# A change to a kernel

A Trainium2 kernel in Tile. Each change is traced through the code before it is run; then its result is given, and at the end why.

## The inputs

From the reference program:

~~~python
D_MODEL = 2048
BATCH = 1
SEQ = 512
DEPTH = 1
GRID_W = 64
CTX_LEN = 256
EPS = 1e-6
N_MOD = 6
RW_HEAD_DIM = 64
RW_WIDTH = D_MODEL // 2
RW_HEADS = RW_WIDTH // RW_HEAD_DIM
DECAY_LORA = 64
AAA_LORA = 64
GATE_LORA = 160
LNX_EPS = 64e-5
RW_STATE_COLS = 2 * RW_WIDTH + 2 * DECAY_LORA + 2 * AAA_LORA
RW_COLS = RW_STATE_COLS + RW_WIDTH + GATE_LORA
RET_WIDTH = D_MODEL - RW_WIDTH
RET_HEADS = 8
RET_HEAD_DIM = RET_WIDTH // RET_HEADS
RET_CHUNK = 128
ROPE_BASE = 10000.0
RET_STATE_COLS = 2 * RET_WIDTH
RET_COLS = 4 * RET_WIDTH
P_IN = RW_COLS + RET_COLS
D_MIX = RW_WIDTH + RET_WIDTH
D_FF = 5632
kernel_name = 'hybrid_rwkv7_retention_convglu_dit'
_first_inputs = setup_inputs
~~~

The reference program's inputs, by name, type and shape:

~~~text
x: float32 [1, 512, 2048]
c: float32 [1, 2048]
ctx: float32 [1, 256, 2048]
c_ctx: float32 [2048]
w_ada: float32 [1, 2048, 12288]
b_ada: float32 [1, 12288]
norm_pre_mix: float32 [1, 2048]
norm_post_mix: float32 [1, 2048]
norm_pre_ffn: float32 [1, 2048]
norm_post_ffn: float32 [1, 2048]
w_in: float32 [1, 2048, 7584]
rw_conv: float32 [1, 3, 3488]
rw_w0: float32 [1, 2, 1024]
rw_w_up: float32 [1, 2, 64, 1024]
rw_a0: float32 [1, 2, 1024]
rw_a_up: float32 [1, 2, 64, 1024]
rw_g_up: float32 [1, 160, 1024]
rw_k_k: float32 [1, 1024]
rw_k_a: float32 [1, 1024]
rw_r_k: float32 [1, 16, 64]
rw_lnx_w: float32 [1, 1024]
rw_lnx_b: float32 [1, 1024]
w_out: float32 [1, 2048, 2048]
ffn_w_gate: float32 [1, 2048, 5632]
ffn_w_up: float32 [1, 2048, 5632]
ffn_conv: float32 [1, 3, 3, 5632]
ffn_conv_b: float32 [1, 5632]
ffn_w_down: float32 [1, 5632, 2048]
~~~

## The kernel

This version passes the check below. Parts that the changes do not touch are left out, as marked.

~~~python
import math
from contextlib import ExitStack
import numpy as np
import concourse.bass as bass
from concourse import mybir
F32 = mybir.dt.float32
F32R = mybir.dt.float32r
AF = mybir.ActivationFunctionType
ALU = mybir.AluOpType
PSUM = bass.MemoryType.PSUM
DRAM = bass.MemoryType.DRAM
D = 2048
KT = D // 128
L = 512
LC = 256
NP = 8
NH = 8
NF = 44
NQ = 4
FQ = NF // NQ
CDEC = math.exp(-0.5)
T_WD, T_AD, T_K, T_V, T_R, T_G0, T_RK, T_RV, T_RQ, T_RG = 16, 17, 0, 8, 18, 26, 27, 35, 43, 51
PK_K, PK_A, PR_K, PLNW, PLNB, PW0, PA0, PNPRE, PNPOST, PFPRE, PFPOST, PCONV, PFCB, PFCW, PBADA = range(15)
PLEN = [NP, NP, NP, NP, NP, 2 * NP, 2 * NP, KT, KT, KT, KT, 28 * 3, NF, NF * 9, 96]
POFF = np.concatenate([[0], np.cumsum(PLEN)]).tolist()
NPAR = POFF[-1]
class Obj:
    pass
def flat(ap):
    return ap.rearrange("p s t -> p (s t)")
class Kernel:
    def __init__(self, tc, a, out):
        self.tc, self.nc, self.a, self.out = tc, tc.nc, a, out
        self.es = ExitStack()
    def pool(self, es, name, bufs=1, **kw):
        return es.enter_context(self.tc.tile_pool(name=name, bufs=bufs, **kw))
    def bank(self):
        return self.ps_rw.tile([128, 512], F32, name="bank")
    def gbank(self):
        return self.ps_g.tile([128, 512], F32, name="gbank")
    def cbank(self):
        return self.ps_c.tile([128, 512], F32, name="cbank" if self.ps_c is not self.ps_rw else "bank")
    def t2(self):
        return self.work.tile([128, 520], F32, name="t2", bufs=10)
    def t4(self):
        return self.work.tile([128, 1024], F32, name="t4", bufs=3)
    def t1(self):
        return self.work.tile([128, 256], F32, name="t1", bufs=2)
    def sv(self):
        return self.work.tile([128, 2, 2, 128], F32, name="sv", bufs=3)
    def w(self):
        return self.work.tile([128, 256], F32, name="w", bufs=3)
    def half(self, src, pool, bufs):
        nc = self.nc
        n, m = src.shape[1:]
        raw = self.wp.tile([128, 8, 128], F32, name="raw", bufs=2)
        nc.sync.dma_start(raw[:, 0:n, 0:m], src)
        hi = pool.tile([128, 8, 128], F32R, name="whi", bufs=bufs)
        lo = pool.tile([128, 8, 128], F32R, name="wlo", bufs=bufs)
        nc.scalar.copy(hi[:, 0:n, 0:m], raw[:, 0:n, 0:m])
        nc.vector.tensor_tensor(lo[:, 0:n, 0:m], raw[:, 0:n, 0:m], hi[:, 0:n, 0:m].bitcast(F32), op=ALU.subtract)
        return hi[:, :, 0:m], lo[:, :, 0:m]
    def weights(self, src, nk):
        for k0 in range(0, nk, 8):
            n = min(8, nk - k0)
            hi, lo = self.half(src[:, k0:k0 + n], self.wp, 2)
            for k in range(n):
                yield k0 + k, hi[:, k], lo[:, k]
    def gemm(self, src, nk, xh, xl):
        m = src.shape[2]
        ps = self.gbank()
        n = xh(0).shape[1]
        o = ps[0:m, 0:n]
        for k, hi, lo in self.weights(src, nk):
            self.nc.tensor.matmul(o, hi, xh(k), start=(k == 0), stop=False)
            self.nc.tensor.matmul(o, hi, xl(k), start=False, stop=False)
            self.nc.tensor.matmul(o, lo, xh(k), start=False, stop=(k == nk - 1))
        return o
    def split(self, src, hi, lo, bias=None):
        nc = self.nc
        if bias is None:
            nc.scalar.copy(hi, src)
            nc.vector.tensor_tensor(lo, src, hi.bitcast(F32), op=ALU.subtract)
        else:
            nc.scalar.activation(hi, src, AF.Identity, bias=bias)
            nc.vector.scalar_tensor_tensor(lo, src, bias, hi.bitcast(F32), op0=ALU.add, op1=ALU.subtract)
    def par(self, i, n=None):
        return self.prm[:, POFF[i]:POFF[i + 1]]
    def run(self):
        nc, a = self.nc, self.a
        with ExitStack() as es:
            self.cp = self.pool(es, "const")
            self.wp = self.pool(es, "weights")
            self.dr = self.pool(es, "dram", space=DRAM)
            self.setup()
            with ExitStack() as es1:
                self.keep = self.pool(es1, "keep")
                self.lo = [[self.keep.tile([128, n], F32, name=f"{c}{n}") for c in ("tw", "ta")] for n in (LC, L)]
                with ExitStack() as es2:
                    self.ps_g = self.pool(es2, "ps_g", bufs=3, space=PSUM)
                    self.ps_rw = self.ps_c = self.pool(es2, "ps_rw", bufs=5, space=PSUM)
                    self.xp = self.pool(es2, "x_lat", side="right", reuse_waits="tile")
                    with ExitStack() as es3:
                        self.xc = self.pool(es3, "x_ctx", side="right", reuse_waits="tile")
                        with ExitStack() as es4:
                            self.sp = self.pool(es4, "start", side="right", reuse_waits="tile")
                            self.start()
                        self.rcon = self.pool(es1, "rw_const")
                        self.rw_setup()
                        self.context_proj()
                    with ExitStack() as es3:
                        self.work = self.pool(es3, "work_ctx", reuse_waits="tile")
                        self.bw = self.work
                        self.context()
                        self.latent_proj_ret()
                    with ExitStack() as es3:
                        self.rp = self.pool(es3, "ret", reuse_waits="tile")
                        self.latent_gate()
                        for h in range(NH):
                            self.retention(h)
                            self.latent_proj_rw(h)
                with ExitStack() as es2:
                    self.ps_c = self.pool(es2, "ps_c", bufs=4, space=PSUM)
                    self.ps_rw = self.pool(es2, "ps_p", bufs=4, space=PSUM)
                    self.work = self.pool(es2, "work", reuse_waits="tile")
                    bw = [self.pool(es2, f"batch{i}", reuse_waits="tile") for i in range(2)]
                    self.bw = bw[0]
                    B = self.latent(0)
                    for p in range(NP):
                        self.rw_chain(B)
                        old = B
                        if p + 1 < NP:
                            self.bw = bw[(p + 1) % 2]
                            B = self.latent(p + 1)
                        self.rw_out(old)
                        self.ada_rest(p)
            self.ps_g = self.pool(es, "ps_g2", bufs=5, space=PSUM)
            self.ps_rw = self.pool(es, "ps_rw2", bufs=3, space=PSUM)
            with ExitStack() as es1:
                self.fp = self.pool(es1, "ffn_h", reuse_waits="tile")
                with ExitStack() as es2:
                    self.mp = self.pool(es2, "mix", side="right", reuse_waits="tile")
                    self.mix_out()
                with ExitStack() as es2:
                    self.qp = self.pool(es2, "ffn", reuse_waits="tile")
                    self.ffn()
    def const(self, name, pool=None, dtype=F32):
        src = self.a[name]
        t = (pool or self.cp).tile(list(src.shape), dtype, name="c_" + name)
        self.nc.sync.dma_start(t, src)
        return t
    def setup(self):
        nc = self.nc
# ... lines 154 to 157 left out
        self.ones = self.cp.tile([128, 128], F32, name="ones")
        nc.vector.memset(self.ones, 1.0)
        self.eps = self.cp.tile([128, 1], F32, name="eps")
        nc.vector.memset(self.eps, 1e-6)
        self.sc = self.cp.tile([128, KT, 32], F32, name="sc")
        nc.vector.memset(self.sc, 0.0)
        nc.scalar.activation(self.sc[:, :, 0:2], self.cc, AF.Silu)
        self.s1 = self.cp.tile([128, KT, 2], F32, name="s1")
        self.sh1 = self.cp.tile([128, KT, 2], F32, name="sh1")
        self.mod = self.cp.tile([128, 4, KT], F32, name="mod")
        self.conv_w = self.par(PCONV).rearrange("p (t w) -> p t w", w=3)
        self.states = self.dr.tile([NP, 64, 2, 128], F32, name="states")
        self.kv_c = self.dr.tile([2, NP, 128, LC], F32, name="kv_c")
        self.kvr = self.dr.tile([3, NP, 128, L], F32, name="kvr")
        self.ret_s = self.dr.tile([NH, 128, 2, 128], F32, name="ret_s")
        self.ret_t = self.dr.tile([4, NH, 128, L], F32, name="ret_t")
        self.o_mix = self.dr.tile([KT, 128, L], F32, name="o_mix")
    def rw_setup(self):
# ... lines 176 to 179 left out
        self.smask = self.const("smask", P)
        self.cmask = self.const("cmask", P)
        self.rdec = self.const("rdec", P)
        self.k_k, self.k_a, self.r_k = self.par(PK_K), self.par(PK_A), self.par(PR_K)
        self.lnx_w, self.lnx_b = self.par(PLNW), self.par(PLNB)
        self.kah = P.tile([128, NP], F32, name="kah")
        self.kam = P.tile([128, NP], F32, name="kam")
        self.w0h = P.tile([128, 2, NP], F32, name="w0h")
        self.a0h = P.tile([128, 2, NP], F32, name="a0h")
        nc.vector.tensor_scalar(self.kah, self.k_a, 0.5, None, op0=ALU.mult)
        nc.vector.tensor_scalar(self.kam, self.k_a, -0.5, 1.0, op0=ALU.mult, op1=ALU.add)
        nc.vector.tensor_scalar(self.w0h.rearrange("p d n -> p (d n)"), self.par(PW0), 0.5, None, op0=ALU.mult)
        nc.vector.tensor_scalar(self.a0h.rearrange("p d n -> p (d n)"), self.par(PA0), 0.5, None, op0=ALU.mult)
        self.eps12 = P.tile([128, 1], F32, name="eps12")
        nc.vector.memset(self.eps12, 1e-12)
        self.epslnx = P.tile([128, 1], F32, name="epslnx")
        nc.vector.memset(self.epslnx, 64e-5)
        self.sg0 = P.tile([128, L], F32, name="sg0")
        self.sg1 = P.tile([32, L], F32, name="sg1")
    def ada_block(self, pool, src, tag="ada", bufs=3):
        nc = self.nc
        ps = self.bank()
        for k0 in range(0, KT, 4):
            w = pool.tile([128, 4, 256], F32, name=tag, bufs=bufs)
            nc.sync.dma_start(w, src[:, k0:k0 + 4])
            for k in range(4):
                kt = k0 + k
                q = kt % 4
                nc.tensor.matmul(ps[32 * q:32 * q + 32, 0:256], self.sc[:, kt], w[:, k], start=(kt < 4), stop=(kt >= KT - 4))
        t = pool.tile([128, 256], F32, name=tag + "_t", bufs=2)
        nc.scalar.copy(t, ps[:, 0:256])
        pt = self.bank()
        for i in range(2):
            nc.tensor.matmul(pt[:, 2 * i:2 * i + 2], t[:, 128 * i:128 * i + 128], self.sel, start=True, stop=True)
        return pt
    def rstd(self, pool, ss, n, width, name):
        nc = self.nc
        r = pool.tile([128, n], F32, name=name)
        nc.scalar.activation(r, ss, AF.Sqrt, scale=1.0 / width, bias=self.eps)
        nc.vector.reciprocal(r, r)
        return r
    def start(self):
        nc, a, sp = self.nc, self.a, self.sp
        xs, rs = [], []
        for pool, name, n, tag in ((self.xc, "ctxT", LC, "cl"), (self.xp, "xT", L, "xl")):
            ps = self.gbank()
            raw = []
            for k in range(KT):
                t = pool.tile([128, n], F32, name=f"{tag}r{k}", tag=f"{tag}{k}")
                nc.sync.dma_start(t, a[name][:, k])
                sq = sp.tile([128, L], F32, name="sq", bufs=2)[:, 0:n]
                nc.scalar.activation(sq, t, AF.Square)
                nc.tensor.matmul(ps[:, 0:n], self.ones, sq, start=(k == 0), stop=(k == KT - 1))
                raw.append(t)
            xs.append(raw)
            rs.append(self.rstd(sp, ps[:, 0:n], n, D, f"r{n}"))
        b = self.par(PBADA).rearrange("p (m k) -> p m k", m=6)
        npre = self.par(PNPRE)
        tiles = (T_WD, T_AD, T_K, T_V)
        pl = [self.gbank() for _ in range(3)] + [self.bank()]
        pc = [self.bank() for _ in range(2)]
        self.xh, self.xl, self.xch, self.xcl = [], [], [], []
        def mod(k):
            pt = self.ada_block(sp, a["ada1"][k], bufs=5)
            nc.vector.tensor_scalar(self.sh1[:, k], pt[:, 0:2], b[:, 0, k:k + 1], None, op0=ALU.add)
            t = sp.tile([128, 2], F32, name="sc1", bufs=2)
            nc.vector.tensor_scalar(t, pt[:, 2:4], b[:, 1, k:k + 1], 1.0, op0=ALU.add, op1=ALU.add)
            nc.vector.tensor_scalar(self.s1[:, k], t, npre[:, k:k + 1], None, op0=ALU.mult)
            for i, (pool, n, c, his, los) in enumerate(((self.xc, LC, "c", self.xch, self.xcl), (self.xp, L, "x", self.xh, self.xl))):
                y = sp.tile([128, L], F32, name="y", bufs=2)[:, 0:n]
                nc.vector.scalar_tensor_tensor(y, xs[i][k], self.s1[:, k, 1 - i:2 - i], rs[i], op0=ALU.mult, op1=ALU.mult)
                his.append(pool.tile([128, n], F32R, name=f"{c}h{k}"))
                los.append(pool.tile([128, n], F32R, name=f"{c}l{k}", tag=f"{c}l{k}"))
                self.split(y, his[k], los[k], bias=self.sh1[:, k, 1 - i:2 - i])
        mod(0)
        for k in range(KT):
            if k % 8 == 0:
                ws = []
                for i, tile in enumerate(tiles):
                    j = (k // 8) * len(tiles) + i
                    ws.append(self.half(a["w_in"][tile][:, k:k + 8], *((sp, 4) if j % 6 >= 2 else (self.wp, 2))))
            if k + 1 < KT:
                mod(k + 1)
            for i in range(len(tiles)):
                hi, lo = (w[:, k % 8] for w in ws[i])
                for o, xh, xl, first, last in ((pl[i], self.xh[k], self.xl[k], True, True),
                                               (pc[i // 2][:, LC * (i % 2):LC * (i % 2) + LC], self.xch[k], self.xcl[k], i % 2 == 0, i % 2 == 1)):
                    nc.tensor.matmul(o, hi, xh, start=(first and k == 0), stop=False)
                    nc.tensor.matmul(o, hi, xl, start=False, stop=False)
                    nc.tensor.matmul(o, lo, xh, start=False, stop=(last and k == KT - 1))
        for ctx in (True, False):
            for i in range(2):
                self.lora(ctx, i, pc[0][:, LC * i:LC * i + LC] if ctx else pl[i])
            for i in range(2):
                self.rw_store(ctx, i, 0, pc[1][:, LC * i:LC * i + LC] if ctx else pl[2 + i])
    def proj(self, tile, ctx):
        src = self.a["w_g1"] if tile is None else self.a["w_in"][tile]
        if ctx:
            return self.gemm(src, KT, lambda k: self.xch[k], lambda k: self.xcl[k])
        return self.gemm(src, KT, lambda k: self.xh[k], lambda k: self.xl[k])
    def conv3(self, ps, out, ci):
        nc = self.nc
        m, n = out.shape
        w = self.conv_w[0:m, ci]
        nc.scalar.activation(out, ps, AF.Copy, scale=w[:, 1:2])
        nc.vector.scalar_tensor_tensor(out[:, 1:n], ps[:, 0:n - 1], w[:, 0:1], out[:, 1:n], op0=ALU.mult, op1=ALU.add)
        nc.vector.scalar_tensor_tensor(out[:, 0:n - 1], ps[:, 1:n], w[:, 2:3], out[:, 0:n - 1], op0=ALU.mult, op1=ALU.add)
    def ev(self):
        return self.keep.tile([128, L], F32, name="ev", bufs=2)
    def lora(self, ctx, i, ps):
        nc = self.nc
        n = LC if ctx else L
        dst = self.lo[0 if ctx else 1][i]
        if i == 1:
            self.conv3(ps, dst, T_AD)
        else:
            t = self.ev()[:, 0:n]
            self.conv3(ps, t, T_WD)
            nc.scalar.activation(dst, t, AF.Tanh)
    def rw_store(self, ctx, i, p, ps):
        t = self.ev()[:, 0:(LC if ctx else L)]
        self.conv3(ps, t, (T_K, T_V, T_R)[i] + p)
        self.nc.sync.dma_start(self.kv_c[i, p] if ctx else self.kvr[i, p], t)
    def context_proj(self):
        for p in range(1, NP):
            for i in range(2):
                self.rw_store(True, i, p, self.proj((T_K, T_V)[i] + p, True))
        for h in range(NH):
            self.ret_context(h)
    def rw_load(self, ctx, i, groups):
        t = self.bw.tile([128, 8, 64], F32, name="kvr"[i])
        for s0, n, p in groups:
            self.nc.sync.dma_start(flat(t[:, s0:s0 + n]), self.kv_c[i, p] if ctx else self.kvr[i, p])
        return t
    def context(self):
        for b in range(NP // 2):
            B = Obj()
            B.groups = [(0, 4, 2 * b), (4, 4, 2 * b + 1)]
            B.r, B.first = None, True
            B.k, B.v = (self.rw_load(True, i, B.groups) for i in range(2))
            B.tw = lambda d, s0, n: self.lo[0][0][64 * d:64 * d + 64]
            B.ta = lambda d, s0, n: self.lo[0][1][64 * d:64 * d + 64]
            self.rw_prep(B)
            self.rw_chain(B)
    def latent_proj_ret(self):
        nc = self.nc
        for h in range(NH):
            for i, tile in enumerate((T_RK, T_RV, T_RQ, T_RG)):
                t = self.ev()
                nc.scalar.activation(t, self.proj(tile + h, False), AF.Silu if i == 3 else AF.Copy)
                nc.sync.dma_start(self.ret_t[i, h], t)
    def latent_gate(self):
        nc = self.nc
        for tile, m, ci, dst in ((T_G0, 128, T_G0, self.sg0), (None, 32, 27, self.sg1)):
            t = self.ev()[0:m]
            self.conv3(self.proj(tile, False), t, ci)
            nc.scalar.activation(dst, t, AF.Sigmoid)
    def latent_proj_rw(self, p):
        for i in range(3):
            if p or i == 2:
                self.rw_store(False, i, p, self.proj((T_K, T_V, T_R)[i] + p, False))
    def latent(self, p):
        B = Obj()
        B.groups = [(0, 8, p)]
        B.first = False
        B.k, B.v, B.r = (self.rw_load(False, i, B.groups) for i in range(3))
        B.tw = lambda d, s0, n: self.lo[1][0][64 * d:64 * d + 64]
        B.ta = lambda d, s0, n: self.lo[1][1][64 * d:64 * d + 64]
        self.rw_prep(B)
        return B
    def ret_context(self, h):
        nc = self.nc
# ... lines 352 to 356 left out
        nc.scalar.copy(v, pv)
        pt = self.bank()
        for c in range(2):
            nc.tensor.transpose(pt[:, c * 128:(c + 1) * 128], k[:, c * 128:(c + 1) * 128], self.ident)
            nc.tensor.transpose(pt[:, (2 + c) * 128:(3 + c) * 128], v[:, c * 128:(c + 1) * 128], self.ident)
        vt = self.xc.tile([128, 256], F32, name="rcv", bufs=1)
        nc.scalar.copy(vt, pt[:, 256:512])
        kt = self.xc.tile([128, 512], F32, name="rck", bufs=1)
        for c in range(2):
            for d in range(2):
                nc.vector.tensor_scalar(kt[:, (2 * d + c) * 128:(2 * d + c + 1) * 128], pt[:, c * 128:(c + 1) * 128],
                                        self.rdec[:, h, 2 * d + c:2 * d + c + 1], None, op0=ALU.mult)
        ps = self.bank()
        for d in range(2):
            for c in range(2):
# ... lines 372 to 376 left out
    def retention(self, h):
        nc, a, rp = self.nc, self.a, self.rp
        if h == 0:
            self.rope = rp.tile([128, 4, L], F32, name="rope")
            nc.sync.dma_start(self.rope, a["rope"])
        dec = rp.tile([128, 896], F32, name="dec", bufs=2)
        nc.sync.dma_start(dec, a["rtab"][h])
        gam = rp.tile([128, 2, L], F32, name="gam", bufs=2)
        nc.sync.dma_start(gam, a["rgam"][h:h + 1].broadcast_to([128, 2, L]))
        st = rp.tile([128, 2, 128], F32, name="rst", bufs=2)
        nc.sync.dma_start(st, self.ret_s[h])
        def ld(i, name):
            t = rp.tile([128, L], F32, name=name, bufs=2)
            nc.sync.dma_start(t, self.ret_t[i, h])
            return t
        v, g = ld(1, "rv"), ld(3, "rg")
        rot = []
        for j, i in enumerate((2, 0)):
            x = ld(i, "rx")
            xs = rp.tile([128, L], F32, name="rxs", bufs=2)
# ... lines 397 to 399 left out
            y = rp.tile([128, L], F32, name="rot", bufs=4)
            nc.vector.tensor_tensor(y, x, self.rope[:, 2 * j], op=ALU.mult)
            t = rp.tile([128, L], F32, name="rtmp", bufs=2)
# ... lines 403 to 406 left out
        qd = rp.tile([128, 2, L], F32, name="qd", bufs=2)
        nc.gpsimd.tensor_tensor(qd[:, 0], q, gam[:, 0], op=ALU.mult)
        nc.gpsimd.tensor_tensor(qd[:, 1], q, gam[:, 1], op=ALU.mult)
        pv = self.bank()
        for c in range(4):
            nc.tensor.transpose(pv[:, c * 128:(c + 1) * 128], v[:, c * 128:(c + 1) * 128], self.ident)
        vt = rp.tile([128, 4, 128], F32, name="rvt", bufs=2)
        nc.scalar.copy(flat(vt), pv)
        pr = []
        for c in range(4):
            ps = self.bank()
            nc.tensor.matmul(ps, k[:, c * 128:(c + 1) * 128], q, start=True, stop=True)
            t = rp.tile([128, L], F32, name="prob", bufs=4)
            nc.vector.tensor_tensor(t, ps, dec[:, 384 - 128 * c:896 - 128 * c], op=ALU.mult)
            pr.append(t)
        py = self.gbank()
        for c in range(4):
            nc.tensor.matmul(py, vt[:, c], pr[c], start=(c == 0), stop=False)
        for d in range(2):
            nc.tensor.matmul(py, st[:, d], qd[:, d], start=False, stop=(d == 1))
        sq = rp.tile([128, L], F32, name="rsq", bufs=2)
        nc.scalar.activation(sq, py, AF.Square)
        pn = self.bank()
        nc.tensor.matmul(pn, self.ones, sq, start=True, stop=True)
        sd = rp.tile([128, L], F32, name="rsd", bufs=2)
        nc.scalar.activation(sd, pn, AF.Sqrt, scale=1.0 / 128, bias=self.eps)
        nc.vector.reciprocal(sd, sd)
        o = rp.tile([128, L], F32, name="ro", bufs=2)
        nc.vector.tensor_tensor(o, py, sd, op=ALU.mult)
        nc.vector.tensor_tensor(o, o, g, op=ALU.mult)
        nc.sync.dma_start(self.o_mix[NP + h], o)
    def ada_rest(self, p):
        nc = self.nc
        if p == 0:
            self.ap = self.work
        b = self.par(PBADA).rearrange("p (m k) -> p m k", m=6)
        for i in range(4 * p, 4 * p + 4):
            m, j = divmod(i, KT // 2)
            pt = self.ada_block(self.ap, self.a["ada2"][m, j], bufs=2)
            nc.vector.tensor_tensor(self.mod[:, m, 2 * j:2 * j + 2], pt[:, 0:4:2], b[:, 2 + m, 2 * j:2 * j + 2], op=ALU.add)
        if p < NP - 1:
            return
        nc.vector.tensor_tensor(self.mod[:, 0], self.mod[:, 0], self.par(PNPOST), op=ALU.mult)
        nc.vector.scalar_tensor_tensor(self.mod[:, 2], self.mod[:, 2], 1.0, self.par(PFPRE), op0=ALU.add, op1=ALU.mult)
        nc.vector.tensor_tensor(self.mod[:, 3], self.mod[:, 3], self.par(PFPOST), op=ALU.mult)
    def mix_out(self):
        nc, a, mp = self.nc, self.a, self.mp
        oh, ol = [], []
        for k in range(KT):
            t = mp.tile([128, L], F32, name="om", bufs=2)
            nc.sync.dma_start(t, self.o_mix[k])
            h, l = self.fp.tile([128, L], F32R, name=f"hh{k}"), self.fp.tile([128, L], F32R, name=f"hl{k}")
# ... lines 459 to 461 left out
        acc = mp.tile([128, L], F32, name="acc")
        ys = []
        for c in range(KT):
            ps = self.gemm(a["w_out"][c], KT, lambda k: oh[k], lambda k: ol[k])
            y = mp.tile([128, L], F32, name=f"y{c}")
# ... lines 467 to 469 left out
        ps = self.bank()
        nc.tensor.matmul(ps, self.ones, acc, start=True, stop=True)
        r = self.rstd(mp, ps, L, D, "r1")
        self.x1 = self.dr.tile([KT, 128, L], F32, name="x1")
        acc2 = mp.tile([128, L], F32, name="acc2")
        for c in range(KT):
            x = mp.tile([128, L], F32, name="xin", bufs=3)
# ... lines 477 to 481 left out
        ps = self.bank()
        nc.tensor.matmul(ps, self.ones, acc2, start=True, stop=True)
        r = self.rstd(mp, ps, L, D, "r2")
        self.hh = [self.fp.tile([128, L], F32R, name=f"hh{k}") for k in range(KT)]
        self.hl = [self.fp.tile([128, L], F32R, name=f"hl{k}") for k in range(KT)]
        for c in range(KT):
            t = mp.tile([128, L], F32, name="ht", bufs=3)
            nc.vector.scalar_tensor_tensor(t, ys[c], self.mod[:, 2, c:c + 1], r, op0=ALU.mult, op1=ALU.mult)
            self.split(t, self.hh[c], self.hl[c], bias=self.mod[:, 1, c:c + 1])
    def add_square(self, pool, acc, src, first):
        nc = self.nc
        if first:
            nc.scalar.activation(acc, src, AF.Square)
        else:
            sq = pool.tile([128, L], F32, name="sqs", bufs=2)
            nc.scalar.activation(sq, src, AF.Square)
            nc.vector.tensor_tensor(acc, acc, sq, op=ALU.add)
    def ffn(self):
# ... lines 500 to 503 left out
        for i in range(2):
            gpad = qp.tile([128, 10, 66], F32, name=f"grid{i}")
            nc.gpsimd.memset(gpad, 0.0)
            grids.append(gpad)
        yacc = [qp.tile([128, L], F32, name=f"yf{c}") for c in range(KT)]
        xh, xl = (lambda k: self.hh[k]), (lambda k: self.hl[k])
        ss = qp.tile([128, L], F32, name="ss")
        for q in range(NQ):
            dh = [qp.tile([128, L], F32R, name=f"dh{j}") for j in range(FQ)]
            dl = [qp.tile([128, L], F32R, name=f"dl{j}") for j in range(FQ)]
            for j in range(FQ):
# ... lines 515 to 518 left out
                acc = qp.tile([128, 8, 64], F32, name="cacc", bufs=2)
# ... lines 520 to 523 left out
                s = qp.tile([128, L], F32, name="sil", bufs=2)
                nc.scalar.activation(s, flat(acc), AF.Silu)
                pu = self.gemm(a["w_up_ffn"][f], KT, xh, xl)
                hid = qp.tile([128, L], F32, name="hid", bufs=2)
                nc.vector.tensor_tensor(hid, pu, s, op=ALU.mult)
                self.split(hid, dh[j], dl[j])
            for c in range(KT):
# ... lines 531 to 535 left out
                if q == NQ - 1:
                    self.add_square(qp, ss, yacc[c], c == 0)
        ps = self.bank()
        nc.tensor.matmul(ps, self.ones, ss, start=True, stop=True)
        r = self.rstd(qp, ps, L, D, "r3")
        for c in range(KT):
            x = qp.tile([128, L], F32, name="xres", bufs=3)
# ... lines 543 to 546 left out
    def rw_prep(self, B):
        nc, work = self.nc, self.work
        ctx = B.r is None
        B.up = {}
        for s0, n, p in B.groups:
            B.up[p] = work.tile([128, 4, 128], F32, name="up", bufs=2)
            nc.sync.dma_start(B.up[p], self.a["ups"][p])
        sq = self.t2()
        for s0, n, p in B.groups:
            nc.scalar.activation(sq[:, s0 * 64:(s0 + n) * 64], flat(B.k[:, s0:s0 + n]), AF.Square, scale=self.k_k[:, p:p + 1])
        ps = self.bank()
        nc.tensor.matmul(ps, self.ones_blk, sq[:, 0:512], start=True, stop=True)
        n1 = self.t2()
        nc.scalar.activation(n1[:, 0:512], ps, AF.Sqrt, bias=self.eps12)
        n2 = self.t2()
        nc.vector.reciprocal(n2[:, 0:512], n1[:, 0:512])
        B.kkn = work.tile([128, 8, 64], F32, name="kkn")
# ... lines 564 to 566 left out
        B.rt = self.bw.tile([128, 2, 8, 128], F32, name="rt")
        B.vt = self.bw.tile([128, 8, 128], F32, name="vt")[64:128]
        pv = self.bank()
        for j in range(4):
            nc.tensor.transpose(pv[:, j * 128:(j + 1) * 128], flat(B.v[:, 2 * j:2 * j + 2]), self.ident)
# ... lines 572 to 575 left out
        for d in range(2):
            pz = self.bank()
            for s0, n, p in B.groups:
                nc.tensor.matmul(pz[:, s0 * 64:(s0 + n) * 64], B.up[p][64 * d:64 * d + 64, 0], B.tw(d, s0, n),
                                 start=True, stop=True)
            s = self.t2()
            sv3 = s.rearrange("p (s t) -> p s t", t=65)
            z = 0 if d == 0 else 64
            nc.gpsimd.memset(sv3[:, :, z:z + 1], 0.0)
            sv = sv3[:, :, 1 - d:65 - d]
# ... lines 586 to 589 left out
            B.sw.append(s)
            pz = self.bank()
            for s0, n, p in B.groups:
                nc.tensor.matmul(pz[:, s0 * 64:(s0 + n) * 64], B.up[p][64 * d:64 * d + 64, 1], B.ta(d, s0, n),
                                 start=True, stop=True)
            a = self.t2()
            for s0, n, p in B.groups:
                nc.scalar.activation(a[:, s0 * 64:(s0 + n) * 64], pz[:, s0 * 64:(s0 + n) * 64], AF.Tanh, bias=self.a0h[:, d, p:p + 1], scale=0.5)
            B.sa.append(a)
        B.xa, B.bkt = [], []
        B.nt = work.tile([128, 16, 64], F32, name="nt")
        B.lc = self.bw.tile([64, 8, 2, 2], F32, name="lc")
# ... lines 602 to 605 left out
    def rw_dir(self, B, d):
        nc, work = self.nc, self.work
        ctx = B.r is None
        c = self.t2()
        s = B.sw[d]
        if d == 0:
            nc.vector.tensor_tensor_scan(c, self.smask, s, 0.0, op0=ALU.mult, op1=ALU.add)
        else:
            nc.vector.tensor_tensor_scan(c[:, ::-1], self.smask, s[:, ::-1], 0.0, op0=ALU.mult, op1=ALU.add)
        lam, ilam = self.t2(), self.t2()
        nc.scalar.activation(lam, c, AF.Exp, scale=-CDEC / 2)
        nc.scalar.activation(ilam, c, AF.Exp, scale=CDEC / 2)
        lv, iv = lam.rearrange("p (s t) -> p s t", t=65), ilam.rearrange("p (s t) -> p s t", t=65)
        linc, lprev = lv[:, :, 1 - d:65 - d], lv[:, :, d:64 + d]
        iinc = iv[:, :, 1 - d:65 - d]
        lend = lv[:, :, 64] if d == 0 else lv[:, :, 0]
        for s0, n, p in B.groups:
            o = B.lc[:, s0:s0 + n, d] if d == 0 else B.lc[:, s0:s0 + n, d][:, ::-1]
            for h in range(2):
                nc.gpsimd.tensor_copy(o[:, :, h], lend[64 * h:64 * h + 64, s0:s0 + n])
        a = B.sa[d]
        u = self.t2()
        for s0, n, p in B.groups:
            sl = slice(s0 * 64, (s0 + n) * 64)
            nc.scalar.activation(u[:, sl], a[:, sl], AF.Identity, scale=self.kah[:, p:p + 1], bias=self.kam[:, p:p + 1])
        kd = self.t2()
        kdv = kd[:, 0:512].rearrange("p (s t) -> p s t", t=64)
        nc.vector.tensor_tensor(kd[:, 0:512], u[:, 0:512], flat(B.k), op=ALU.mult)
        if not ctx:
            if d == 0:
                B.kd = kd
            else:
                nc.gpsimd.tensor_tensor(B.kd[:, 0:512], B.kd[:, 0:512], kd[:, 0:512], op=ALU.add)
        bk = self.t4().rearrange("p (s c) -> p s c", c=128)
        nc.vector.tensor_tensor(bk[:, :, 64:128], kdv, iinc, op=ALU.mult)
        b = self.t2()
        nc.vector.scalar_tensor_tensor(b[:, 0:512], a[:, 0:512], 1.0, flat(B.kkn), op0=ALU.add, op1=ALU.mult)
        nc.vector.scalar_tensor_tensor(bk[:, :, 0:64], b[:, 0:512].rearrange("p (s t) -> p s t", t=64), -0.5, iinc, op0=ALU.mult, op1=ALU.mult)
        W = 64 if ctx else 128
        xa = self.bw.tile([128, 8, 2, W], F32, name=f"xa{d}")
        B.xa.append(xa)
        own = xa[:, :, 0]
        nc.vector.tensor_tensor(own[:, :, 0:64], B.kkn, lprev, op=ALU.mult)
        if not ctx:
            nc.vector.tensor_tensor(own[:, :, 64:128], B.r, linc, op=ALU.mult)
        bkt = self.bw.tile([128, 8, 128], F32, name=f"bkt{d}")
        B.bkt.append(bkt)
        for q in range(2):
            pt = self.bank()
            for j in range(4):
                nc.tensor.transpose(pt[:, j * 128:(j + 1) * 128], bk[:, 4 * q + j], self.ident)
            nc.scalar.copy(flat(bkt[:, 4 * q:4 * q + 4]), pt)
        nc.vector.tensor_copy(xa[0:64, :, 1], xa[64:128, :, 0])
        ns = 512 // W
# ... lines 660 to 662 left out
        for q in range(8 // ns):
            sl = slice(q * ns, (q + 1) * ns)
            banks = []
            for h in range(2):
                pg = self.bank()
                hr = slice(64 * h, 64 * h + 64)
                for j in range(ns):
                    nc.tensor.matmul(pg[:, j * W:(j + 1) * W], bk[hr, q * ns + j], own[hr, q * ns + j], start=True, stop=True)
                banks.append(pg)
            for h in range(2):
                pv = banks[h].rearrange("p (u c) -> p u c", c=W)
                nc.vector.tensor_tensor(nt[:, sl, h], pv[0:64, :, 0:64], mask[0:64, None, 0:64].broadcast_to([64, ns, 64]), op=ALU.mult)
                if not ctx:
                    nc.vector.tensor_tensor(rb[:, sl, h], pv[0:64, :, 64:128], mask[0:64, None, 64:128].broadcast_to([64, ns, 64]), op=ALU.mult)
                nc.vector.tensor_tensor(xa[64:128, sl, h], pv[64:128], mask[64:128, None, :].broadcast_to([64, ns, W]), op=ALU.mult)
    def rw_solve(self, B):
        nc, work = self.nc, self.work
        z = self.t4()
        for d in range(2):
            rows = slice(64 * d, 64 * d + 64)
            src = B.nt[rows].rearrange("p u (a t) -> p t a u", a=2)
            dst = z[rows].rearrange("p (i j) -> p i j" if d == 0 else "p (j i) -> p i j", i=32)
            nc.vector.transpose(dst.rearrange("p i (a u) -> p i a u", a=2), src)
        zz = z.rearrange("p (i j) -> p i j", i=32)
# ... lines 687 to 692 left out
        B.tt = B.rt.rearrange("p d s (h c) -> p d (s h) c", h=2)
        tx = self.t4().rearrange("p (u c) -> p u c", c=64)
        for d in range(2):
            rows = slice(64 * d, 64 * d + 64)
            byi, byj = z[rows].rearrange("p (i j) -> p i j", i=32), z[rows].rearrange("p (i j) -> p j i", i=32)
            first, other = (byi, byj) if d == 0 else (byj, byi)
            for src, dst in ((first, B.tt[64:128, d]), (other, tx[rows])):
                nc.vector.transpose(dst.rearrange("p u (a t) -> p t a u", a=2), src.rearrange("p t (a u) -> p t a u", a=2))
        c0, c1 = slice(0, 32), slice(32, 64)
        for d in range(2):
            lo, hi = slice(64, 96), slice(96, 128)
            er, ec, pr, oc = (lo, c1, hi, c0) if d == 0 else (hi, c0, lo, c1)
            xr = slice(0, 32) if d == 0 else slice(96, 128)
            p1 = self.bank()
            for u in range(16):
                nc.tensor.matmul(p1[pr, u * 32:(u + 1) * 32], B.nt[xr, u, ec], tx[xr, u, oc], start=True, stop=True)
            v1 = self.t2()
            nc.scalar.copy(v1[pr, 0:512], p1[pr])
            p2 = self.bank()
            for u in range(16):
                nc.tensor.matmul(p2[er, u * 32:(u + 1) * 32], v1[pr, u * 32:(u + 1) * 32], B.tt[pr, d, u, ec], start=True, stop=True)
            nc.gpsimd.memset(B.tt[pr, d, :, oc], 0.0)
            nc.scalar.copy(B.tt[er, d, :, ec], p2[er].rearrange("p (u c) -> p u c", c=32))
    def rw_chain(self, B):
        nc, work = self.nc, self.work
        ctx = B.r is None
        if not ctx:
            B.yb = work.tile([128, 8, 128], F32, name="yb")
        cur = {}
        def load(st, slots, first):
            sv = self.sv()
            for d in range(2):
                nc.gpsimd.tensor_copy(sv[64:128, :, d], B.vt[:, slots[d]][:, None, :].broadcast_to([64, 2, 128]))
            return sv
        nsteps = B.groups[0][1]
        for i in range(nsteps):
            for s0, n, p in B.groups:
                st = s0 + i
                slots = (st, s0 + n - 1 - i)
                if i == 0:
                    sv = load(st, slots, True)
                    if B.first:
                        nc.gpsimd.memset(sv[0:64, 0], 0.0)
                    else:
                        nc.sync.dma_start(sv[0:64, 0], self.states[p])
                else:
                    sv = cur[p]
                pw = self.cbank()
# ... lines 741 to 752 left out
                last = i == nsteps - 1
                if not (last and not ctx):
                    pn = self.cbank()
                    for d in range(2):
# ... lines 757 to 761 left out
                    if last:
                        dst = self.w().rearrange("p (d c) -> p d c", d=2)[0:64]
                    else:
                        nx = load(st + 1, (slots[0] + 1, slots[1] - 1), False)
                        cur[p] = nx
                        dst = nx[0:64, 0]
                    nc.vector.tensor_tensor(dst.rearrange("p d (h c) -> p (d h) c", h=2), t.rearrange("p (u c) -> p u c", c=64),
                                            B.lc[:, st].rearrange("p d h -> p (d h)")[:, :, None].broadcast_to([64, 4, 64]), op=ALU.mult)
                    if last:
                        nc.sync.dma_start(self.states[p], dst)
                if not ctx:
                    py = self.cbank()
                    for d in range(2):
                        rb = B.rt[0:64, d].rearrange("p s (h c) -> p s h c", h=2)
                        for h in range(2):
                            o = py[64 * d:64 * d + 64, h * 64:h * 64 + 64]
                            nc.tensor.matmul(o, B.xa[d][:, slots[d], h, 64:128], sv[:, 0, d, h * 64:h * 64 + 64], start=True, stop=False)
                            nc.tensor.matmul(o, rb[:, slots[d], h], sv[0:64, 1, d, h * 64:h * 64 + 64], start=False, stop=True)
                    for d in range(2):
                        r = slice(64 * d, 64 * d + 64)
                        nc.scalar.copy(B.yb[r, slots[d]], py[r, 0:128])
    def rw_out(self, B):
        nc = self.nc
        p = B.groups[0][2]
        py = self.bank()
        for c in range(8):
            nc.tensor.matmul(py[:, c * 64:(c + 1) * 64], B.yb[:, c], self.ident2, start=True, stop=True)
        y = self.t2()[:, 0:512]
        nc.scalar.copy(y, py)
        pc = self.bank()
        nc.tensor.matmul(pc, self.centre, y, start=True, stop=True)
        sq = self.t2()[:, 0:512]
        nc.scalar.activation(sq, pc, AF.Square)
        pvar = self.bank()
        nc.tensor.matmul(pvar, self.ones_blk, sq, start=True, stop=True)
        sd = self.t2()[:, 0:512]
        nc.scalar.activation(sd, pvar, AF.Sqrt, scale=1.0 / 64, bias=self.epslnx)
        rs = self.t2()[:, 0:512]
        nc.vector.reciprocal(rs, sd)
        yn = self.t2()[:, 0:512]
        nc.vector.scalar_tensor_tensor(yn, pc, self.lnx_w[:, p:p + 1], rs, op0=ALU.mult, op1=ALU.mult)
        bt = self.t2()[:, 0:512]
        nc.vector.scalar_tensor_tensor(bt, B.kd[:, 0:512], self.r_k[:, p:p + 1], flat(B.r), op0=ALU.mult, op1=ALU.mult)
        pb = self.bank()
        nc.tensor.matmul(pb, self.ones_blk, bt, start=True, stop=True)
        bv = self.t2()[:, 0:512]
        nc.vector.tensor_tensor(bv, pb, flat(B.v), op=ALU.mult)
        y3 = self.t2()[:, 0:512]
        nc.vector.scalar_tensor_tensor(y3, yn, self.lnx_b[:, p:p + 1], bv, op0=ALU.add, op1=ALU.add)
        pg = self.bank()
        nc.tensor.matmul(pg, B.up[p][:, 2], self.sg0, start=True, stop=False)
        nc.tensor.matmul(pg, B.up[p][0:32, 3], self.sg1, start=False, stop=True)
        o = self.t2()[:, 0:512]
        nc.vector.tensor_tensor(o, y3, pg, op=ALU.mult)
        nc.sync.dma_start(self.o_mix[p], o)
def _constants():
    f = np.float32
    c = {}
    c["ident"] = np.eye(128, dtype=f)
    c["ident2"] = np.concatenate([np.eye(64)] * 2).astype(f)
    ob = np.kron(np.eye(2), np.ones((64, 64))).astype(f)
    c["ones_blk"] = ob
    c["centre"] = (np.eye(128) - ob / 64).astype(f)
    sel = np.zeros((128, 2), f)
    for q in range(4):
        sel[32 * q, 0] = sel[32 * q + 1, 1] = 1.0
    c["sel"] = sel
    m = np.ones((8, 65), f)
    m[:, 0] = 0
    c["smask"] = np.ascontiguousarray(np.broadcast_to(m.reshape(1, 520), (128, 520)))
    i = np.arange(64)
    cm = np.zeros((128, 2, 128), f)
    for d, (s, t) in enumerate(((i[:, None], i[None]), (i[None], i[:, None]))):
        cm[:, d, 0:64] = np.tile(s < t, (2, 1))
        cm[:, d, 64:] = np.tile(s <= t, (2, 1))
    c["cmask"] = cm
    lg = np.log(1.0 - 2.0 ** (-5.0 - np.arange(NH, dtype=np.float64)))
    pos = np.arange(LC, dtype=np.float64)
    sc = 128.0 ** -0.5
    rd = np.zeros((128, NH, 4), f)
    for h in range(NH):
        fwd, bwd = np.exp((LC - 1 - pos) * lg[h]) * sc, np.exp(pos * lg[h]) * sc
        for k in range(2):
            rd[:, h, k] = fwd[128 * k:128 * k + 128]
            rd[:, h, 2 + k] = bwd[128 * k:128 * k + 128]
    c["rdec"] = rd
    x = np.abs(np.arange(896)[None, :] - 384 - np.arange(128)[:, None])
    c["rtab"] = np.exp(x[None] * lg[:, None, None]).astype(f)
    n = np.arange(L, dtype=np.float64)
    c["rgam"] = np.stack([np.exp((n + 1)[None] * lg[:, None]), np.exp((L - n)[None] * lg[:, None])], 1).astype(f)
    inv = 10000.0 ** (-np.arange(32, dtype=np.float64) / 32)
    t = np.arange(L)
    ar, ac = inv[:, None] * (t // 64)[None], inv[:, None] * (t % 64)[None]
    cos = np.concatenate([np.cos(ar)] * 2 + [np.cos(ac)] * 2)
    sin = np.concatenate([-np.sin(ar), np.sin(ar), -np.sin(ac), np.sin(ac)])
    c["rope"] = np.stack([cos, sin, cos * sc, sin * sc], 1).astype(f)
    return c
def _layout(i):
    def cols(w):
        k, n = w.shape
        return np.ascontiguousarray(w.reshape(k // 128, 128, n // 128, 128).transpose(2, 1, 0, 3))
    def vec(v):
        return v.reshape(-1, 128).T
    a = {}
    a["xT"] = np.ascontiguousarray(i["x"][0].T.reshape(KT, 128, L).transpose(1, 0, 2))
# ... lines 867 to 891 left out
    a["prm"] = np.ascontiguousarray(np.concatenate(parts, 1))
    return a
def kernel(**inputs):
    import concourse.bacc as bacc
# ... lines 896 to 900 left out
    aps = {k: nc.dram_tensor(k, v.shape, mybir.dt.from_np(v.dtype), kind="ExternalInput").ap() for k, v in arrays.items()}
    out = nc.dram_tensor("out", (128, KT, L), F32, kind="ExternalOutput").ap()
    with tile.TileContext(nc) as tc:
        Kernel(tc, aps, out).run()
    r = run_bass_kernel_spmd(nc, [arrays], core_ids=[0])
    return np.ascontiguousarray(r.results[0]["out"].transpose(1, 0, 2).reshape(1, D, L).transpose(0, 2, 1))
~~~

## The check

Each version is built for the chip and then run in the instruction-level simulator with its race detector on. The run must end, and the outputs must be finite and agree with the reference within bounds. A version can fail by a data race, a semaphore race, a deadlock, NaN or inf, wrong values, a read of memory that it has not written, or a refusal by the build. The simulator fills memory that was never written with NaN and refuses most reads of bytes that still belong to an earlier tile. Tile gives a tile its slot at its first write; tiles of one tag take their slots in the order in which the code first writes them, while other ready work may be reordered; a deadlock over slots is found when the kernel is built. The race detector takes semaphore waits and drains, with what follows from them, as order. Queue order serves between TensorE's matmuls and transposes, except in the row-tile case below; on another engine it does not order a compute instruction's write after an earlier compute instruction's read, whatever the distance. It also counts as data races, when nothing orders them, two engines on one PSUM bank and 32-partition quadrant, reads included; two matmuls from different row tiles of one tiling mode into one bank and quadrant; and two Pool instructions in which different Q7 cores both read or both write the same 16 partitions, the cores being counted from each operand's start partition. A wait on an engine's compute instruction covers its earlier compute instructions. Most reads of SBUF or PSUM bytes last written under another tensor's name are refused, padding included.

## Change 1, to the kernel above

~~~diff
--- before.py
+++ after.py
@@ -38,12 +38,16 @@
         return self.ps_rw.tile([128, 512], F32, name="bank")
     def gbank(self):
         return self.ps_g.tile([128, 512], F32, name="gbank")
+    def obank(self):
+        return self.ps_o.tile([128, 512], F32, name="obank" if self.ps_o is not self.ps_rw else "bank")
     def cbank(self):
         return self.ps_c.tile([128, 512], F32, name="cbank" if self.ps_c is not self.ps_rw else "bank")
     def t2(self):
-        return self.work.tile([128, 520], F32, name="t2", bufs=10)
+        return self.work.tile([128, 520], F32, name="t2", bufs=9)
+    def o2(self):
+        return self.work.tile([128, 512], F32, name="o2", bufs=4)
     def t4(self):
-        return self.work.tile([128, 1024], F32, name="t4", bufs=3)
+        return self.work.tile([128, 1024], F32, name="t4", bufs=2)
     def t1(self):
         return self.work.tile([128, 256], F32, name="t1", bufs=2)
     def sv(self):
@@ -98,7 +102,7 @@
                 self.lo = [[self.keep.tile([128, n], F32, name=f"{c}{n}") for c in ("tw", "ta")] for n in (LC, L)]
                 with ExitStack() as es2:
                     self.ps_g = self.pool(es2, "ps_g", bufs=3, space=PSUM)
-                    self.ps_rw = self.ps_c = self.pool(es2, "ps_rw", bufs=5, space=PSUM)
+                    self.ps_rw = self.ps_c = self.ps_o = self.pool(es2, "ps_rw", bufs=5, space=PSUM)
                     self.xp = self.pool(es2, "x_lat", side="right", reuse_waits="tile")
                     with ExitStack() as es3:
                         self.xc = self.pool(es3, "x_ctx", side="right", reuse_waits="tile")
@@ -120,8 +124,9 @@
                             self.retention(h)
                             self.latent_proj_rw(h)
                 with ExitStack() as es2:
-                    self.ps_c = self.pool(es2, "ps_c", bufs=4, space=PSUM)
-                    self.ps_rw = self.pool(es2, "ps_p", bufs=4, space=PSUM)
+                    self.ps_c = self.pool(es2, "ps_c", bufs=3, space=PSUM)
+                    self.ps_rw = self.pool(es2, "ps_p", bufs=3, space=PSUM)
+                    self.ps_o = self.pool(es2, "ps_m", bufs=2, space=PSUM)
                     self.work = self.pool(es2, "work", reuse_waits="tile")
                     bw = [self.pool(es2, f"batch{i}", reuse_waits="tile") for i in range(2)]
                     self.bw = bw[0]
@@ -198,7 +203,7 @@
         self.sg1 = P.tile([32, L], F32, name="sg1")
     def ada_block(self, pool, src, tag="ada", bufs=3):
         nc = self.nc
-        ps = self.bank()
+        ps = self.obank()
         for k0 in range(0, KT, 4):
             w = pool.tile([128, 4, 256], F32, name=tag, bufs=bufs)
             nc.sync.dma_start(w, src[:, k0:k0 + 4])
@@ -208,7 +213,7 @@
                 nc.tensor.matmul(ps[32 * q:32 * q + 32, 0:256], self.sc[:, kt], w[:, k], start=(kt < 4), stop=(kt >= KT - 4))
         t = pool.tile([128, 256], F32, name=tag + "_t", bufs=2)
         nc.scalar.copy(t, ps[:, 0:256])
-        pt = self.bank()
+        pt = self.obank()
         for i in range(2):
             nc.tensor.matmul(pt[:, 2 * i:2 * i + 2], t[:, 128 * i:128 * i + 128], self.sel, start=True, stop=True)
         return pt
@@ -783,35 +788,35 @@
     def rw_out(self, B):
         nc = self.nc
         p = B.groups[0][2]
-        py = self.bank()
+        py = self.obank()
         for c in range(8):
             nc.tensor.matmul(py[:, c * 64:(c + 1) * 64], B.yb[:, c], self.ident2, start=True, stop=True)
-        y = self.t2()[:, 0:512]
+        y = self.o2()[:, 0:512]
         nc.scalar.copy(y, py)
-        pc = self.bank()
+        pc = self.obank()
         nc.tensor.matmul(pc, self.centre, y, start=True, stop=True)
-        sq = self.t2()[:, 0:512]
+        sq = self.o2()[:, 0:512]
         nc.scalar.activation(sq, pc, AF.Square)
-        pvar = self.bank()
+        pvar = self.obank()
         nc.tensor.matmul(pvar, self.ones_blk, sq, start=True, stop=True)
-        sd = self.t2()[:, 0:512]
+        sd = self.o2()[:, 0:512]
         nc.scalar.activation(sd, pvar, AF.Sqrt, scale=1.0 / 64, bias=self.epslnx)
-        rs = self.t2()[:, 0:512]
+        rs = self.o2()[:, 0:512]
         nc.vector.reciprocal(rs, sd)
-        yn = self.t2()[:, 0:512]
+        yn = self.o2()[:, 0:512]
         nc.vector.scalar_tensor_tensor(yn, pc, self.lnx_w[:, p:p + 1], rs, op0=ALU.mult, op1=ALU.mult)
-        bt = self.t2()[:, 0:512]
+        bt = self.o2()[:, 0:512]
         nc.vector.scalar_tensor_tensor(bt, B.kd[:, 0:512], self.r_k[:, p:p + 1], flat(B.r), op0=ALU.mult, op1=ALU.mult)
-        pb = self.bank()
+        pb = self.obank()
         nc.tensor.matmul(pb, self.ones_blk, bt, start=True, stop=True)
-        bv = self.t2()[:, 0:512]
+        bv = self.o2()[:, 0:512]
         nc.vector.tensor_tensor(bv, pb, flat(B.v), op=ALU.mult)
-        y3 = self.t2()[:, 0:512]
+        y3 = self.o2()[:, 0:512]
         nc.vector.scalar_tensor_tensor(y3, yn, self.lnx_b[:, p:p + 1], bv, op0=ALU.add, op1=ALU.add)
-        pg = self.bank()
+        pg = self.obank()
         nc.tensor.matmul(pg, B.up[p][:, 2], self.sg0, start=True, stop=False)
         nc.tensor.matmul(pg, B.up[p][0:32, 3], self.sg1, start=False, stop=True)
-        o = self.t2()[:, 0:512]
+        o = self.o2()[:, 0:512]
         nc.vector.tensor_tensor(o, y3, pg, op=ALU.mult)
         nc.sync.dma_start(self.o_mix[p], o)
 def _constants():
~~~

### Trace

1. The diff, hunk by hunk.
 - Accessors: `obank()` is added (PSUM, tag "obank", or "bank" when `ps_o is ps_rw`). `t2` drops from 10 to 9 slots of 2080 B. `o2` is added, 4 slots of 2048 B. `t4` drops from 3 to 2 slots of 4096 B.
 - First phase: `ps_o` becomes an alias of the 5-bank `ps_rw`.
 - Latent phase: `ps_c` 4 to 3, `ps_p` 4 to 3, new `ps_m` with 2.
 - `ada_block`: `ps` and `pt` come from `obank()`.
 - `rw_out`: five PSUM tiles move to `obank()`, nine SBUF tiles move to `o2()`.

2. PSUM totals and names. Latent phase: 3 + 3 + 2 = 8 banks, and a partition has 8. The first phase stays at 3 + 5. In `start`, `ps_o is self.ps_rw` holds, so the tag is "bank", as before. There `pl[3]` and `pc[0..1]` hold three of five, leaving two for `ps` and `pt`. In the latent phase `ps_rw` is `ps_p` and `ps_o` is `ps_m`, so the tag is "obank" in `ps_m`. After that phase closes, is `obank` still called? `mix_out` and `ffn` show `self.bank()` and `self.gemm`, and `ada_block` is called only by `start` and `ada_rest`. No printed call reaches the closed pool.

3. Two "obank" slots in `rw_out`. Trip: `py` slot 0, read by `scalar.copy(y, py)`. `pc` slot 1, read by the Square and later by `yn`. `pvar` needs slot 0: `py` ended at the copy. `pb` needs a slot: `pvar` ends at `sd`, which is traced before `pb` and needs only `pvar`. `pg` needs another: `pc` ends at `yn`, traced before `bt`. No tile needs a third bank, because `pc` plus `pvar` is the peak. `ada_block`: `ps` ends at the copy to `t`, and `pt` ends at the `self.mod` add. The four blocks per p follow `rw_out(old)` in code order. Could block i+1's `ps` be stuck behind `pt`? The add of block i needs only `pt` and `b`, so it frees. Two suffice.

4. Four "o2" slots. y, sq, sd, rs fill four. `yn` needs one: y ended at the `centre` matmul. `bt` takes sq's, released by the `pvar` matmul. `bv` takes sd's, released by the reciprocal. `y3` needs a slot while yn and bv are live: rs ended at yn, bt ended at the `pb` matmul. `o` takes bt's or rs's. For the next p, a later `o2` tile may wait on the store of `o`, which waits on nothing later. Peak is at most four and every release is by an earlier instruction.

5. Nine "t2" slots. `B.kd` of the old batch outlives the whole of `latent(p + 1)`, since `rw_out(old)` is traced after it. Does the new batch then fit in the other eight? At `rw_dir(B, 0)`: old kd, sw0, sw1, sa0, sa1 = 5. c makes 6; its scan releases sw0, leaving 5. lam, ilam: 7. c is done after ilam, so 6; u: 7; kd0: 8; u is then done; b: 8. At `rw_dir(B, 1)`: old kd, kd0, sw1, sa1, c = 5; sw1 goes; lam, ilam: 6. c goes; u: 6; kd: 7; u goes; b: 7. `rw_solve` has v1 twice beside two kd's: 4. Peak is 8 against 9.

6. Could two old kd's be held? At `latent(p + 2)` the kd of p is released by `rw_out(p)`, traced earlier and now dependent on "o2" and "obank" only, besides the chain. Even unreleased, it makes 9. The first writes of "t2" in `latent(p + 2)` therefore cannot be blocked by work behind them. In `context`, `if not ctx` keeps kd from being held, so the peak is lower. Left-out lines in `rw_prep` could take another "t2", but the printed sw and sa tiles leave room at that point.

7. Two "t4" slots. bk of d=0 is live till its `pg` matmuls; bk of d=1 takes slot 1. z takes slot 0 when bk0 is done, and `tx` needs slot 1 when bk1 is done. Printed live pairs never exceed two. Lines 687 to 692, between z and tx, are left out; one temporary there would be released before `tx`, and more is not guessed at.

8. Three banks for the chain and three for prep. `rw_dir` keeps `banks` for h=0 and h=1, both traced before the reads: 2 of 3. The transposes' `pt` ends at `scalar.copy`. `rw_solve`: p1, p2: 2. The chain prints pw, pn, py, three at most if none is released early; part of it (741 to 752) is left out. Each step's pw is consumed before the next step depends on it, so the count closes on the printed names.

9. Space. `work` grows by 8192 - 2080 - 4096 = 2016 B. Sum in the latent phase:
 - constants: 3104 (ones, eps padded, sc, s1, sh1, mod) + prm 3040 + cc 128 + ident 512 + sel 32 + ident2 256 + ones_blk 512 + centre 512 = 8096.
 - `rw_const`: 2080 + 1024 + 128 + 256 + 2048 + 2048 = 7584.
 - weights 24576, keep 6144 + 4096 = 10240.
 - work: t2 18720, o2 8192, t4 8192, sv 6144, w 3072, t1 2048, up 4096, kkn 2048, nt 4096, yb 4096, ada 8192, ada_t 2048 = 70944.
 - batch: 6144 + 8192 + 4096 + 128 + 16384 + 8192 = 43136, twice 86272.
 Total 207712. The Trainium skill (SBUF page) gives about 208 KiB usable. About 5,100 B remain, less whatever left-out tags take. `work_ctx` has no "o2" and shrinks.

10. Bytes and legality. Every `o2` tile is written over [0:512] by its first instruction before any read, so nothing stale is seen. The VectorE operands `pc`, `pb` and `pg` are each the only PSUM input of their instruction, within the limit the skill's PSUM page states. Matmul outputs are 512 fp32, one bank.

11. Orders. Could the old and new pools collide on a PSUM bank and quadrant? Two live tiles never share a bank, and Tile makes the waits for a slot's next user. In `ada_block` the four 32-partition outputs are column tiles with K=128, all from one row tile; moving them to another bank changes no row tile. The Pool instructions are untouched. `B.kd` is added to by Pool at d=1 and read by VectorE's `bt`, a tracked dependency.

12. Weighing. No printed count exceeds its slots: 8 of 9, 2 of 2, 4 of 4, 2 of 2, 8 banks. The riskiest access is the old batch's `B.kd` held across `latent(p + 1)` with nine slots; it closes with `scan(c, ..., s, ...)` releasing sw0 and the multiply into kd releasing u, which keep the peak at 8. Residual risk is space and the left-out lines of `rw_solve` and `rw_chain`. The forecast is that the version passes.

Verdict before the run: it passes the check (chance of passing: 84 in 100).

### Result

The version passed the check.

## Why change 1 passed

A near version deadlocked:

~~~text
DeadlockException: Deadlock detected!
Tile gbank_423 (needed by I-426, InstMatmult from kernel.py::211) is waiting for a slot of tag 'gbank' (without tag= or offset=, a tile's tag is its name) of pool 'ps_g' (bufs=3); all of that tag's slots are held by gbank_277, gbank_278, gbank_279.
Tile ada_500 (needed by I-501, InstDMACopy from kernel.py::207) is waiting for a slot of tag 'ada' (without tag= or offset=, a tile's tag is its name) of pool 'start' (bufs=5); all of that tag's slots are held by ada_424, ada_430, ada_436, ada_442, ada_494.
[cut]
~~~

From that version to this one (the hunks that bear on the fault; 4 others are left out):

~~~diff
--- before.py
+++ after.py
@@ -39,4 +39,6 @@
     def gbank(self):
         return self.ps_g.tile([128, 512], F32, name="gbank")
+    def obank(self):
+        return self.ps_o.tile([128, 512], F32, name="obank" if self.ps_o is not self.ps_rw else "bank")
     def cbank(self):
         return self.ps_c.tile([128, 512], F32, name="cbank" if self.ps_c is not self.ps_rw else "bank")
@@ -101,5 +103,5 @@
                 with ExitStack() as es2:
                     self.ps_g = self.pool(es2, "ps_g", bufs=3, space=PSUM)
-                    self.ps_rw = self.ps_c = self.pool(es2, "ps_rw", bufs=5, space=PSUM)
+                    self.ps_rw = self.ps_c = self.ps_o = self.pool(es2, "ps_rw", bufs=5, space=PSUM)
                     self.xp = self.pool(es2, "x_lat", side="right", reuse_waits="tile")
                     with ExitStack() as es3:
@@ -202,5 +204,5 @@
     def ada_block(self, pool, src, tag="ada", bufs=3):
         nc = self.nc
-        ps = self.gbank()
+        ps = self.obank()
         for k0 in range(0, KT, 4):
             w = pool.tile([128, 4, 256], F32, name=tag, bufs=bufs)
@@ -212,5 +214,5 @@
         t = pool.tile([128, 256], F32, name=tag + "_t", bufs=2)
         nc.scalar.copy(t, ps[:, 0:256])
-        pt = self.gbank()
+        pt = self.obank()
         for i in range(2):
             nc.tensor.matmul(pt[:, 2 * i:2 * i + 2], t[:, 128 * i:128 * i + 128], self.sel, start=True, stop=True)
~~~

The tightest place is `start`, where `ada_block` runs inside the `k` loop while the projection sums are open. `pl` takes three `gbank()` tiles and one `bank()`, and `pc` takes two `bank()`. All six accumulate until `k == KT - 1`. `ps_g` has three slots, so once the `k = 0` matmuls have first written `pl`, that tag is full for the rest of the loop.

The near version drew `ps` and `pt` from `gbank()`. By the printed allocation order, `gbank_277` to `gbank_279` are `pl[0]` to `pl[2]`, and `gbank_423` is the `ps` of `mod(2)`. `mod(0)` and `mod(1)` come before the first write of `pl`. The held tiles need the later trips, and those need `mod(2)`, a closed cycle. `ada_424` to `ada_442` hold its four weights and `ada_494` the first of `mod(3)`, so `ada_500` waiting is a consequence.

Here `self.ps_rw = self.ps_c = self.ps_o` makes `obank()` return tag "bank" of the five-slot pool. `pl[3]` and `pc` hold three, and two remain for `ps` and `pt`. `ps_o` becomes the separate two-bank `ps_m` only in the latent phase. The rule, a slot stays held until its tile's last use, comes from the message and the code.

On a chip. No chip run of this version is shown, and a pass in the simulator leaves that open.

The trace in hindsight. The forecast was right. Step 2 decided it: in `start` the alias yields tag "bank", three of five slots are held, and two are left for `ps` and `pt`. That is the point on which the near version deadlocked. The peaks in steps 3 to 5 and the byte sum of 207712 in step 9 recount as stated.

Step 10 is false in "Matmul outputs are 512 fp32": `ada_block` writes 256 and 2 columns, and the first matmuls of `rw_out` write 64. All still fit one bank.

Steps 6, 7, 8 and 9 rested partly on left-out lines of `rw_prep`, `rw_solve` and `rw_chain` and on unseen tags; the pass settles those doubts about slots and space for the build.

To carry over. When a shared helper such as `ada_block` is moved to another PSUM pool, check every caller in every phase, and count the accumulators of that tag still open around the call against its `bufs`. A helper that fits the new pool in the latent phase can still deadlock in `start`.
